# A change to a kernel

A Trainium2 kernel in Tile. Each change is traced through the code before it is run; then its result is given, and at the end why.

## The inputs

From the reference program:

~~~python
D_MODEL = 1024
BATCH = 1
SEQ = 512
DEPTH = 2
DEC_BATCH = 8
DEC_SEQ = 1
PAST_LEN = 1024
PAGE_SIZE = 128
N_A = DEPTH // 2
N_B = DEPTH - N_A
MEM_TOKENS = 256
MEM_HEADS = 4
MEM_W = D_MODEL // 4
MEM_HD = MEM_W // MEM_HEADS
MIX_MAIN = D_MODEL - MEM_W
RET_HEADS = 6
RET_HD = MIX_MAIN // RET_HEADS
RET_CHUNK = 128
SWA_HEADS = 12
SWA_KV_HEADS = 4
SWA_HD = MIX_MAIN // SWA_HEADS
WINDOW = 128
D_FF = 4 * D_MODEL
EPS = 1e-6
kernel_name = 'yoco_retention_swa_sink_memory_decoder'
F32 = jnp.float32
_drawn_inputs = setup_inputs
def setup_inputs(seed: int = 0) -> dict:
    key = jax.random.key(seed)
    ks = jax.random.split(key, 24)
    nrm = lambda k, shape, s: s * jax.random.normal(k, shape, jnp.float32)
    gain = lambda k, shape: 1.0 + 0.02 * jax.random.normal(k, shape, jnp.float32)
    return {
        'x_prompt': nrm(ks[0], (BATCH, SEQ, D_MODEL), 1.0),
        'x_sample': nrm(ks[1], (DEC_BATCH, DEC_SEQ, D_MODEL), 1.0),
        'cache_mem_k': nrm(ks[2], (DEPTH, DEC_BATCH, MEM_TOKENS, MEM_HEADS, MEM_HD), 1.0),
        'cache_mem_v': nrm(ks[3], (DEPTH, DEC_BATCH, MEM_TOKENS, MEM_HEADS, MEM_HD), 1.0),
        'state_ret': nrm(ks[4], (N_A, DEC_BATCH, RET_HEADS, RET_HD, RET_HD), 0.3),
        'cache_swa_k': nrm(ks[5], (DEC_BATCH, WINDOW, SWA_KV_HEADS, SWA_HD), 1.0),
        'cache_swa_v': nrm(ks[6], (DEC_BATCH, WINDOW, SWA_KV_HEADS, SWA_HD), 1.0),
        'mem_prompt': nrm(ks[7], (BATCH, MEM_TOKENS, D_MODEL), 1.0),
        'norm_mix': gain(ks[8], (DEPTH, D_MODEL)),
        'w_in_a': nrm(ks[9], (N_A, D_MODEL, 4 * MIX_MAIN + MEM_W), D_MODEL ** -0.5),
        'w_out_a': nrm(ks[10], (N_A, MIX_MAIN + MEM_W, D_MODEL), (MIX_MAIN + MEM_W) ** -0.5),
        'w_in_b': nrm(ks[11], (N_B, D_MODEL, MIX_MAIN + MEM_W), D_MODEL ** -0.5),
        'w_out_b': nrm(ks[12], (N_B, MIX_MAIN + MEM_W, D_MODEL), (MIX_MAIN + MEM_W) ** -0.5),
        'attn_sinks': nrm(ks[13], (N_B, SWA_HEADS), 1.0),
        'norm_mem': gain(ks[14], (DEPTH, D_MODEL)),
        'w_mem_kv': nrm(ks[15], (DEPTH, D_MODEL, 2 * MEM_W), D_MODEL ** -0.5),
        'norm_kv': gain(ks[16], (D_MODEL,)),
        'w_kv': nrm(ks[17], (D_MODEL, 2 * SWA_KV_HEADS * SWA_HD), D_MODEL ** -0.5),
        'norm_mlp': gain(ks[18], (DEPTH, D_MODEL)),
        'w_up': nrm(ks[19], (DEPTH, D_MODEL, D_FF), D_MODEL ** -0.5),
        'w_down': nrm(ks[20], (DEPTH, D_FF, D_MODEL), D_FF ** -0.5),
        'norm_final': gain(ks[21], (D_MODEL,)),
    }
def setup_inputs(seed=0):
    import zlib
    import numpy as np
    out = dict(_drawn_inputs(seed))
    spreads = {}
    factors = {'attn_sinks': 2.854, 'norm_mem': 2.773, 'norm_kv': 7.772, 'norm_final': 7.513}
    for name, (base, spread) in spreads.items():
        noise = np.random.default_rng([zlib.crc32(name.encode()), seed]).standard_normal(out[name].shape)
        drawn = base * np.exp(spread * noise) if base else spread * noise
        out[name] = jnp.asarray(drawn.astype(out[name].dtype))
    for name, factor in factors.items():
        out[name] = (out[name] * factor).astype(out[name].dtype)
    return out
~~~

## The kernel

This version passes the check below. Parts that the changes do not touch are left out, as marked.

~~~python
import itertools
import math
from contextlib import ExitStack, contextmanager
from functools import partial
import numpy as np
import concourse.bacc as bacc
import concourse.bass as bass
import concourse.tile as tile
from concourse import mybir
from concourse.bass_utils import run_bass_kernel_spmd
F32 = mybir.dt.float32
F32R = mybir.dt.float32r
I32 = mybir.dt.int32
AF = mybir.ActivationFunctionType
ALU = mybir.AluOpType
AX = mybir.AxisListType
P = 128
D = 1024
KT = D // P
T = 512
NB = 8
TT = T + NB
HALVES = (slice(0, T // 2), slice(T // 2, TT))
EVEN = TT // 2
MEM = 256
RH = 6
NCH = T // P
SH = 12
FFG = 4
FK = 8
UK = KT // 2
EPS = 1e-6
NEG = -1e30
DK = P ** -0.5
SCALE = 64 ** -0.5
RS = -8192.0
ROLE_7 = ('mm', 'mm', 'ws')
BUFS_F = dict(blk=2, u=5, t=5, ws=2)
ROLE_D = ('wt', 'ot')
ORDER_F = "uddudduddudd"
ENG_UL = "vvvvvvvv"
ENG_T = "vvvp"
ENG_L = "vvpppvp"
ENG_R = dict(a='ppppvppv', m='pppppppv', f='pppppppv', b='vvvvvpvv', y='vppppppv')
ENG_B = "pvvvvvvv"
ENG_W = "pvppppvp"
BUFS_W = dict(wr=3, wh=3, wl=3)
BUFS_A = dict(blk=2, qkv=6, wp=2, mp=4, wpT=3, qw=1, kvs=1, ld=5)
BANKS = dict(mm=3, ws=2, wt=2, ot=1)
ORDER_A = "mhhhmhhhshkkhshkhshshkkkakhaakghhaghhhggghg"
ROLE_W = "mm"
BUFS_B = dict(blk=2, wp=3, mp=4, wpT=6, ld=5)
TAIL_P = (3, 5, 7)
STORES = ((1, 3, 5, 7), (0, 2, 4, 7))
KEEP = 4
POOL_W = (1, 4, 5)
POOL_N = (0, 1)
ORDER_B = "kasakkskasqqsaqwqwqwwqWwWWwWooSSSoSowWWowoWWoo"
def alibi_slopes(n):
    def pow2(m):
        start = 2.0 ** (-8.0 / m)
        return [start ** (i + 1) for i in range(m)]
    if math.log2(n).is_integer():
        s = pow2(n)
    else:
        c = 2 ** int(math.floor(math.log2(n)))
        s = pow2(c) + pow2(2 * c)[0::2][: n - c]
    return np.asarray(s, np.float32)
SLOPES = alibi_slopes(SH)
LOG_G = np.log1p(-(2.0 ** (-5.0 - np.arange(RH)))).astype(np.float32)
G1 = [float(x) for x in np.exp(LOG_G)]
GC = [float(x) for x in np.exp(np.float32(P) * LOG_G)]
def head_of(blk, half):
    return 6 * (blk // 3) + 3 * half + blk % 3
GAINS = ("mix0", "mix1", "mem0", "mem1", "kv", "mlp0", "mlp1", "final")
def constants():
    idx = np.arange(P, dtype=np.float32)
    diff = idx[None, :] - idx[:, None]
    dec = np.where(diff >= 0, np.exp(np.maximum(diff, 0)[None] * LOG_G[:, None, None]), 0.0)
    wq = np.exp((idx + 1.0)[None, :] * LOG_G[:, None])
    dist = idx[:, None] + P - np.arange(2 * P, dtype=np.float32)[None, :]
    sb = np.zeros((P, P + 1), np.float32)
    msk = np.zeros((P, 2, P), np.float32)
    for j in range(4):
        for h in range(SH):
            sb[32 * j + h] = -SLOPES[h] * (P - np.arange(P + 1, dtype=np.float32))
    for b in range(NB):
        msk[b, b // 4, 32 * (b % 4):32 * (b % 4) + 32] = 1.0
    groups = {
        "c": {"ident": np.eye(P), "ones": np.ones((P, 1))},
        "ca": {"decay": (dec * DK).transpose(1, 0, 2), "wq": np.broadcast_to(wq[None], (P, RH, P)),
               "wk": np.exp((P - 1.0 - idx)[:, None] * LOG_G[None, :]) * DK},
        "cb": {"nd": np.where((dist >= 0) & (dist <= P), -dist, NEG), "sbias": sb, "msk": msk},
    }
    return {g: {n: np.ascontiguousarray(a, np.float32).reshape(P, -1) for n, a in c.items()} for g, c in groups.items()}
CONSTS = constants()
def build(tc, d, o):
    nc = tc.nc
    with ExitStack() as ctx:
        pool = lambda name, bufs, **kw: ctx.enter_context(tc.tile_pool(name=name, bufs=bufs, **kw))
        cp = pool("cp", 1)
        wp = pool("wp", 1)
        hp = pool("hp", 11)
# ... lines 104 to 109 left out
        def phase(name, **tags):
            with tc.tile_pool(name=name, bufs=1) as w:
                now["w"], now["tags"] = w, tags
                yield
        def ps(name, role):
            return pp.tile([P, 512], F32, name=name, tag=role, bufs=banks[role])
        def half(name, dt=F32, shape=None):
            return hp.tile(shape or [P, 4, TT], dt, name=name, tag="half")
        def blk(name, shape=None, tag="blk", dt=F32):
            return now["w"].tile(shape or [P, TT], dt, name=name, tag=tag, bufs=now["tags"][tag])
        def ld(name, shape):
            return blk(name, shape, "ld")
        def engine(choice, i, turn=0):
            return nc.gpsimd if choice[len(choice) // 2 * (turn % 2) + i] == "p" else nc.vector
        def small(name, shape, tag=None):
            return sp.tile(shape, F32, name=name, tag=tag or name)
        f = lambda ap: ap.bitcast(F32)
        v2 = lambda ap: ap.rearrange("p (a b) -> p a b", a=2)
        class Pair:
            def __init__(self, name):
                self.name, self.t = name, {}
            def _at(self, part, kt):
                k = part, kt // 4
                if k not in self.t:
                    self.t[k] = half(f"{self.name}{part}{kt // 4}", F32R)
                return self.t[k][:, kt % 4, :]
            def hi(self, kt, sl=slice(0, TT), rows=slice(0, P)):
                return self._at("h", kt)[rows, sl]
            def lo(self, kt, sl=slice(0, TT), rows=slice(0, P)):
                return self._at("l", kt)[rows, sl]
            def put(self, kt, src, sl=slice(0, TT), rows=slice(0, P), eng=nc.vector):
                nc.scalar.copy(out=self.hi(kt, sl, rows), in_=src)
                eng.tensor_sub(out=self.lo(kt, sl, rows), in0=src, in1=f(self.hi(kt, sl, rows)))
        gains = cp.tile([P, len(GAINS), KT], F32, name="gains")
        sinks = cp.tile([P, SH + 1], F32, name="sinks")
        xs = cp.tile([P, KT, TT], F32, name="xs")
        x = [xs[:, kt, :] for kt in range(KT)]
        nc.sync.dma_start(out=gains, in_=d["gains"])
        def const(group, get):
            n = sum(a.shape[1] for a in CONSTS[group].values())
            t = get([P, n], F32, name=group)
            nc.sync.dma_start(out=t, in_=d[group])
            out, i = [], 0
            for a in CONSTS[group].values():
                out.append(t[:, i:i + a.shape[1]])
                i += a.shape[1]
            return out
        ident, ones = const("c", cp.tile)
        def gain(name, kt):
            return gains[:, GAINS.index(name), kt:kt + 1]
        def chunk(src, n, name, place=None, eng=nc.vector, by=None):
            raw = wp.tile([P, n], F32, name=f"{name}r", tag="wr", bufs=BUFS_W["wr"])
            wh, wl = place or (wp.tile([P, n], F32R, name=f"{name}{i}", tag=f"w{i}", bufs=BUFS_W[f"w{i}"]) for i in "hl")
            def fill(s=slice(0, n)):
                nc.sync.dma_start(out=raw[:, s], in_=src[:, s])
                if by:
                    w = raw.rearrange("p (k c) -> p k c", k=KT)
                    nc.gpsimd.tensor_tensor(out=w, in0=w, in1=gains[:, GAINS.index(by), :].unsqueeze(2).to_broadcast([P, KT, n // KT]),
                                            op=ALU.mult)
                nc.scalar.copy(out=wh[:, s], in_=raw[:, s])
                eng.tensor_sub(out=wl[:, s], in0=raw[:, s], in1=f(wh[:, s]))
            return (wh, wl), fill
        def weights(*args, **kw):
            w, fill = chunk(*args, **kw)
            fill()
            return w
        def part(name, s, role="mm"):
            return ps(f"{name}{s}", role)[:, :HALVES[s].stop - HALVES[s].start]
        def product(t, w, act, b, s, order, nb, k):
            wh, wl = w
            for kt in order:
                ws = slice((b * len(k) + kt) * P, (b * len(k) + kt + 1) * P)
                for m, (w, a) in enumerate(((wh, act.hi), (wh, act.lo), (wl, act.hi))):
                    nc.tensor.matmul(t, w[:, ws], a(kt, HALVES[s]), start=kt == k[0] and m == 0, stop=kt == k[-1] and m == 2)
        def project(src, act, name, order=range(KT), nb=1, by=None):
            w = weights(src, len(order) * nb * P, name, by=by)
            for b in range(nb):
                for s, ts in enumerate(HALVES):
                    t = part(f"{name}{b}", s)
                    product(t, w, act, b, s, order, nb, order)
                    yield b, ts, t
        def split(a, kt, g):
            nc.scalar.mul(out=a.hi(kt), in_=x[kt], mul=gain(g, kt))
            nc.vector.scalar_tensor_tensor(
                out=a.lo(kt), in0=x[kt], scalar=gain(g, kt), in1=f(a.hi(kt)), op0=ALU.mult, op1=ALU.subtract)
        def cut(op, j, src, eng):
            h, l = op[:, 0, j, :], op[:, 1, j, :]
            nc.scalar.copy(out=h, in_=src)
            eng.tensor_sub(out=l, in0=src, in1=f(h))
        def operands(name, g, scale):
            op, first = {}, {}
            left, right = slice(0, EVEN), slice(EVEN, TT)
            def combine(i, j, x0, x1, alu):
                t = blk(f"{name}t{i}{j}", [P, EVEN], "t")
                engine(ENG_T, (5, 7, 6, 4).index(i)).tensor_tensor(out=t, in0=x0, in1=x1, op=alu)
                put(i, j, t)
                return t
            def put(i, j, src):
                if i not in op:
                    op[i] = half(f"{name}{i}", F32R, [P, 2, UK, EVEN])
                cut(op[i], j, src, engine(ENG_L, i - 1))
            for kt in range(KT):
                j = kt % UK
                y = blk(f"{name}xg{kt}", tag="u")
                nc.vector.scalar_tensor_tensor(out=y, in0=x[kt], scalar=gain(g, kt), in1=scale, op0=ALU.mult, op1=ALU.mult)
                if kt < UK:
                    first[j] = y
                    put(1, j, y[:, left])
                    combine(5, j, y[:, right], y[:, left], ALU.subtract)
                else:
                    b11, b12, b21, b22 = first[j][:, left], first[j][:, right], y[:, left], y[:, right]
                    t = combine(7, j, b22, b12, ALU.subtract)
# ... lines 222 to 226 left out
        def times(t, w, op, more=False):
            nj = op.shape[2]
            for j in range(nj):
                c = slice(j * P, j * P + P)
                for m, (i, a) in enumerate(((0, 0), (0, 1), (1, 0))):
                    nc.tensor.matmul(t, w[i][:, c], op[:, a, j, :], start=not more and j == 0 and m == 0,
                                     stop=j == nj - 1 and m == 2, skip_group_check=more)
        def seven(src, op, u, name, turn):
            n = UK * P
            raw = [wp.tile([P, KT * P], F32, name=f"{name}r{i}", tag="wr", bufs=BUFS_W["wr"]) for i in range(2)]
# ... lines 237 to 240 left out
            def parts(ids, t):
                h, l = (wp.tile([P, KT * P], F32R, name=f"{name}{i}{ids[0]}", tag=f"w{i}", bufs=BUFS_W[f"w{i}"]) for i in "hl")
                c = slice(0, len(ids) * n)
                nc.scalar.copy(out=h[:, c], in_=t)
                engine(ENG_UL, (1, 5, 3, 4).index(ids[0]), turn).tensor_sub(out=l[:, c], in0=t, in1=f(h[:, c]))
                for i, k in enumerate(ids):
                    ws[k] = h[:, i * n:i * n + n], l[:, i * n:i * n + n]
            def total(i, x0, x1, alu):
                engine(ENG_W, i, turn).tensor_tensor(out=s[i], in0=x0, in1=x1, op=alu)
# ... lines 250 to 292 left out
        class Rms:
            def __init__(self, n, cw, name, tag, direct=False):
                self.n, self.cw, self.name, self.tag, self.direct = n, cw, name, tag, direct
                self.sums = [blk(f"{name}acc", [P, n], tag)]
            def add(self, kt, src):
                acc = self.sums[0]
                sq = acc if kt == 0 else blk(f"{self.name}sq{kt}", [P, self.n], self.tag)
                nc.scalar.square(out=sq, in_=src)
                if kt == KT - 1 and self.direct:
                    self.sums.append(sq)
                elif kt:
                    engine(ENG_R[self.name[0]], 0 if self.direct else kt).tensor_add(out=acc, in0=acc, in1=sq)
            def finish(self, before=None):
# ... lines 306 to 319 left out
                r = rp.tile([P, n], F32, name=f"{name}r", tag="rms")
# ... lines 321 to 323 left out
                    t = ps(f"{name}mt{i}", "wt")
# ... lines 325 to 329 left out
        def rms(name, tag="blk"):
            m = Rms(TT, TT // 5, name, tag)
            for kt in range(KT):
                m.add(kt, x[kt])
            return m
        def evac(out, ts, t, r, scale=1.0):
            nc.vector.scalar_tensor_tensor(out=out[:, ts], in0=t, scalar=scale, in1=r[:, ts], op0=ALU.mult, op1=ALU.mult)
        def normed(m, jobs):
            y, r = m.finish()
            for out, scale in jobs:
                nc.vector.scalar_tensor_tensor(out=out, in0=out, scalar=scale, in1=r, op0=ALU.mult, op1=ALU.mult)
            now["norm"] = y, r
            return r
        def first(m, jobs, scale=1.0, by=None):
            for src, act, name, out in jobs:
                for _, ts, t in project(src, act, name, by=by):
                    nc.scalar.copy(out=out[:, ts], in_=t)
            return normed(m, [(j[-1], scale) for j in jobs])
        def residual(mb, ts, t):
            nc.vector.tensor_add(out=x[mb][:, ts], in0=t, in1=x[mb][:, ts])
        memkv, memx, ca, cb = {}, {}, {}, {}
        def mem_load():
            t = half("memx", shape=[P, KT, MEM])
            nc.sync.dma_start(out=t, in_=d["memT"])
            memx["x"] = [t[:, kt, :] for kt in range(KT)]
        def mem_rms():
            m = Rms(MEM, P, "mem", "qkv")
            for kt in range(KT):
                m.add(kt, memx["x"][kt])
            rt, r = m.finish()
            memx["rt"] = now["w"].tile([P, 2], F32, name="mem_rt")
            memx["r"] = now["w"].tile([P, MEM], F32, name="mem_r")
            nc.vector.tensor_scalar(out=memx["rt"], in0=rt, scalar1=1.0 / RS, scalar2=None, op0=ALU.mult)
            nc.vector.tensor_copy(out=memx["r"], in_=r)
        def mem_kv(l):
# ... lines 365 to 374 left out
            kT = keep.tile([P, 2, MEM], F32, name=f"memk{l}")
            v = keep.tile([P, 2, MEM], F32, name=f"memv{l}")
# ... lines 377 to 400 left out
        def side_by_side(*pairs):
            last = None
            for pair in pairs:
                for m in reversed(pair):
                    i = m()
                    if last is not None:
                        tc.add_manual_dep(i.ins, last.ins.name, mybir.DependencyInfo(
                            mybir.DependencyClass.NoSync, mybir.DependencyReason.DATA), reason="side by side")
                    last = i
        def mem_attention(l, qm, out):
            kT, v = memkv[l]
            rows = [slice(0, 64), slice(64, P)]
            for bl in range(2):
                p = {}
                for qp in range(2):
                    s = [ps(f"ms{l}{bl}{hh}{qp}", "ws").rearrange("p (b m) -> p b m", b=2) for hh in range(2)]
                    side_by_side(*([partial(nc.tensor.matmul, s[hh][:, b, :], qm[bl][r, (2 * qp + b) * P:(2 * qp + b + 1) * P], kT[r, bl, :],
                                            start=True, stop=True) for hh, r in enumerate(rows)] for b in range(2)))
                    for hh in range(2):
                        t = p[hh, qp] = blk(f"p{l}{bl}{hh}{qp}", [P, 2, MEM], "mp")
                        nm, sm, ri = (small(n, [P, 2]) for n in ("nm", "sm", "ri"))
                        nc.vector.tensor_reduce(out=nm, in_=s[hh], axis=AX.X, op=ALU.max, negate=True)
                        for b in range(2):
                            nc.scalar.activation(out=t[:, b, :], in_=s[hh][:, b, :], func=AF.Exp,
                                                 bias=nm[:, b:b + 1], accum_out=sm[:, b:b + 1])
                        nc.vector.reciprocal(out=ri, in_=sm)
                        for b in range(2):
                            nc.vector.tensor_scalar(out=t[:, b, :], in0=t[:, b, :], scalar1=ri[:, b:b + 1], scalar2=None, op0=ALU.mult)
                yield
                pv = ps(f"mo{l}{bl}", "ot")
                for mh in range(2):
                    pT = []
                    for hh in range(2):
                        t = ps(f"mt{l}{bl}{hh}{mh}", "wt")
                        for qb in range(NCH):
                            nc.tensor.transpose(t[:, qb * P:qb * P + P], p[hh, qb // 2][:, qb % 2, mh * P:mh * P + P], ident)
                        pT.append(blk(f"mpT{l}{bl}{hh}{mh}", [P, T], "wpT"))
                        (nc.scalar.copy if hh else nc.vector.tensor_copy)(out=pT[hh], in_=t)
                    side_by_side([partial(nc.tensor.matmul, pv[r, :], v[:, mh, (2 * bl + hh) * 64:(2 * bl + hh) * 64 + 64], pT[hh],
                                          start=mh == 0, stop=mh == 1) for hh, r in enumerate(rows)])
                out.put(6 + bl, pv, slice(0, T))
                yield
        def mem_sample(l, qm, out):
            qdm = now["w"].tile([P, 2, NB, 32], F32, name="qdm")
            nc.gpsimd.memset(qdm, 0.0)
            for bl in range(2):
                for hh in range(2):
                    r = slice(64 * hh, 64 * hh + 64)
                    nc.vector.tensor_copy(out=qdm[r, bl, :, 2 * bl + hh], in_=qm[bl][r, T:TT])
            for g in range(2):
                s = ps(f"ss{l}{g}", "ws")[:, 0:MEM]
                for j in range(4):
                    kc = ld(f"kc{l}{g}{j}", [P, 2, MEM])
                    nc.sync.dma_start(out=kc, in_=d["mem_k"][l, :, 4 * g + j])
                    for bl in range(2):
                        nc.tensor.matmul(s[32 * j:32 * j + 32, :], qdm[:, bl, 4 * g + j, :], kc[:, bl, :],
                                         start=bl == 0, stop=bl == 1, tile_position=(0, 32 * j))
                p = blk(f"sp{l}{g}", [P, MEM], "wp")
                nm, sm, ri = (small(n, [P, 1]) for n in ("snm", "ssm", "sri"))
                nc.vector.tensor_reduce(out=nm, in_=s, axis=AX.X, op=ALU.max, negate=True)
                nc.scalar.activation(out=p, in_=s, func=AF.Exp, bias=nm, accum_out=sm)
                nc.vector.reciprocal(out=ri, in_=sm)
                nc.vector.tensor_scalar(out=p, in0=p, scalar1=ri, scalar2=None, op0=ALU.mult)
                yield
                t = ps(f"st{l}{g}", "wt")[:, 0:MEM]
                for mh in range(2):
                    nc.tensor.transpose(t[:, mh * P:mh * P + P], p[:, mh * P:mh * P + P], ident)
                pT = blk(f"spT{l}{g}", [P, 2, P], "wpT")
                nc.vector.tensor_copy(out=pT.rearrange("p a b -> p (a b)"), in_=t)
                ov = ps(f"sv{l}{g}", "ot")[:, 0:MEM]
                for j in range(4):
                    vc = ld(f"vc{l}{g}{j}", [P, 2, MEM])
                    nc.sync.dma_start(out=vc, in_=d["mem_v"][l, :, 4 * g + j])
                    for mh in range(2):
                        nc.tensor.matmul(ov[32 * j:32 * j + 32, :], pT[:, mh, 32 * j:32 * j + 32], vc[:, mh, :],
                                         start=mh == 0, stop=mh == 1, tile_position=(0, 32 * j))
                osb = blk(f"so{l}{g}", [P, MEM], "wp")
                nc.scalar.copy(out=osb, in_=ov)
                tv = ps(f"sx{l}{g}", "wt")[:, 0:MEM].rearrange("p (l j c) -> p l j c", l=2, j=4)
                for bl in range(2):
                    nc.tensor.transpose(tv[:, bl], osb[:, bl * P:bl * P + P], ident)
                res = small("mres", [P, 2, 4])
                for bl in range(2):
                    for hh in range(2):
                        r = slice(64 * hh, 64 * hh + 64)
                        nc.vector.tensor_copy(out=res[r, bl, :], in_=tv[r, bl, :, 2 * bl + hh])
                for bl in range(2):
                    out.put(6 + bl, res[:, bl, :], slice(T + 4 * g, T + 4 * g + 4))
                yield
        def retention(h, q, k, v, out):
            fl = lambda a: a.rearrange("p a b -> p (a b)")
            tok = [blk(f"{s}tok{h}", [P, NCH, P], "wp") for s in "kv"]
            for i, src in enumerate((k, v)):
                t = ps(f"rt{h}{i}", "wt")
                for n in range(NCH):
                    nc.tensor.transpose(t[:, n * P:n * P + P], src[:, n * P:n * P + P], ident)
                if i == 0:
                    nc.scalar.mul(out=fl(tok[0]), in_=t, mul=ca["wk"][:, h:h + 1])
                else:
                    nc.scalar.copy(out=fl(tok[1]), in_=t)
            ktok, vtok = tok
            qw = blk(f"qw{h}", [P, NCH - 1, P], "qw")
            nc.gpsimd.tensor_mul(out=qw, in0=q[:, P:T].rearrange("p (n q) -> p n q", q=P),
                                 in1=ca["wq"][:, h:h + 1, :].to_broadcast([P, NCH - 1, P]))
            t = ps(f"rs{h}", "ws")
            for n in range(NCH):
                cs = slice(n * P, n * P + P)
                nc.tensor.matmul(t[:, cs], k[:, cs], q[:, cs], start=True, stop=True)
            st = blk(f"sc{h}", [P, NCH, P], "wpT")
            nc.vector.tensor_mul(out=st, in0=t.rearrange("p (n q) -> p n q", n=NCH),
                                 in1=ca["decay"][:, h:h + 1, :].to_broadcast([P, NCH, P]))
            t = ps(f"rk{h}", "ws")
            for n in range(NCH):
                nc.tensor.matmul(t[:, n * P:n * P + P], ktok[:, n, :], vtok[:, n, :], start=True, stop=True)
            S = blk(f"S{h}", [P, NCH, P], "wpT")
            nc.vector.tensor_copy(out=S[:, 0, :], in_=t[:, 0:P])
            for n in range(1, NCH):
                nc.vector.scalar_tensor_tensor(out=S[:, n, :], in0=S[:, n - 1, :], scalar=GC[h],
                                               in1=t[:, n * P:n * P + P], op0=ALU.mult, op1=ALU.add)
            nc.gpsimd.dma_start(out=o["ret_p"][:, h, :], in_=S[:, NCH - 1, :])
            s0 = []
            ks = small("ks", [P, NB])
            nc.vector.tensor_scalar(out=ks, in0=k[:, T:TT], scalar1=DK, scalar2=None, op0=ALU.mult)
            for g in range(2):
                t = ps(f"rb{h}{g}", "wt").rearrange("p (b e) -> p b e", e=P)
                gs = slice(4 * g, 4 * g + 4)
                s0.append(ld(f"s0{h}{g}", [P, 4, P]))
                nc.sync.dma_start(out=s0[g], in_=d["S0"][:, h, gs])
                for j in range(4):
                    b = T + 4 * g + j
                    nc.tensor.transpose(t[:, j, :], v[:, b:b + 1].to_broadcast([P, P]), ident)
                kv = blk(f"kvs{h}{g}", [P, 4, P], "kvs")
                nc.vector.tensor_tensor(out=kv, in0=t, in1=ks[:, gs].unsqueeze(2).to_broadcast([P, 4, P]), op=ALU.mult)
                nc.vector.scalar_tensor_tensor(out=s0[g], in0=s0[g], scalar=G1[h], in1=kv, op0=ALU.mult, op1=ALU.add)
                nc.gpsimd.dma_start(out=o["ret_s"][:, h, gs], in_=s0[g])
            NG = NCH + 2
            to, ts = ps(f"ro{h}", "ot"), ps(f"rp{h}", "ws")
            for n in range(NCH):
                nc.tensor.matmul(to[:, n * P:n * P + P], st[:, n, :], vtok[:, n, :], start=True, stop=n == 0)
                if n:
                    nc.tensor.matmul(to[:, n * P:n * P + P], qw[:, n - 1, :], S[:, n - 1, :], start=False, stop=True)
            for b in range(NB):
                j, g = b % 4, b // 4
                nc.tensor.matmul(ts[32 * j:32 * j + 32, g * P:g * P + P], q[:, T + b:T + b + 1].to_broadcast([P, 32]),
                                 s0[g][:, j, :], start=True, stop=True, tile_position=(0, 32 * j))
            sl = lambda n: to[:, n * P:n * P + P] if n < NCH else ts[:, (n - NCH) * P:(n - NCH) * P + P]
            bs = small("bs", [P, NG, 6])
            mv = small("mv", [P, NG, 2])
# ... lines 549 to 551 left out
            a, y = (small(f"gn{i}", [P, NG]) for i in "ay")
            nc.vector.tensor_scalar(out=a, in0=mv[:, :, 1], scalar1=EPS, scalar2=None, op0=ALU.add)
            rsqrt(y, a)
            nc.vector.tensor_scalar(out=y, in0=y, scalar1=1.0 / RS, scalar2=None, op0=ALU.mult)
            on = blk(f"on{h}", [P, NCH, P], "wp"), blk(f"op{h}", [P, 2, P], "kvs")
            for n in range(NG):
                nc.vector.tensor_scalar(out=on[n // NCH][:, n % NCH, :], in0=sl(n), scalar1=mv[:, n, 0:1], scalar2=y[:, n:n + 1],
                                        op0=ALU.subtract, op1=ALU.mult)
            tx, ty = ps(f"rx{h}", "wt"), ps(f"ry{h}", "wt")
            for n in range(NG):
                nc.tensor.transpose((tx if n < NCH else ty)[:, (n % NCH) * P:(n % NCH) * P + P], on[n // NCH][:, n % NCH, :], ident)
            nc.scalar.copy(out=out[:, 0:T], in_=tx)
            nc.vector.tensor_copy(out=out[:, T:TT].rearrange("p (g j) -> p g j", g=2),
                                  in_=ty[:, 0:2 * P].rearrange("p (g j c) -> p g j c", g=2, j=4)[:, :, :, 0])
        def win_pair(kb, q, kT, vt, out, role):
            rows = [slice(0, 64), slice(64, P)]
            for qb in range(NCH):
                qs = slice(qb * P, qb * P + P)
                k0 = 0 if qb else P
                ks = slice((qb - 1) * P + k0, qb * P + P)
                kbs = range(k0 // P, 2)
                ot = ps(f"wo{kb}{qb}", "ot")
                s = [[ps(f"ws{kb}{qb}{hh}{i}", role if i else "ws").rearrange("p (b m) -> p b m", b=2) for i in range(2)]
                     for hh in range(2)]
                sv = [[s[hh][i // 2][:, i % 2, k0:] for i in range(3)] for hh in range(2)]
                side_by_side(*([partial(nc.tensor.matmul, sv[hh][i], q[3 * kb + i][r, qs], kT[r, ks], start=True, stop=True)
                                for hh, r in enumerate(rows)] for i in range(3)))
                p = blk(f"wp{kb}{qb}", [P, 6, 2 * P], "wp")
                pv = p[:, :, k0:]
                for j in range(6):
                    nc.vector.scalar_tensor_tensor(out=pv[:, j, :], in0=cb["nd"][:, k0:], scalar=float(SLOPES[6 * kb + j]),
                                                   in1=sv[j // 3][j % 3], op0=ALU.mult, op1=ALU.add)
                m, nm, sm, es = (small(f"w{i}", [P, 6]) for i in ("m", "nm", "sm", "es"))
                sk = sinks[:, 6 * kb:6 * kb + 6]
                nc.vector.tensor_reduce(out=m, in_=pv, axis=AX.X, op=ALU.max)
                nc.vector.tensor_max(out=m, in0=m, in1=sk)
                nc.vector.tensor_scalar(out=nm, in0=m, scalar1=-1.0, scalar2=None, op0=ALU.mult)
                nc.vector.tensor_sub(out=es, in0=sk, in1=m)
                nc.scalar.activation(out=es, in_=es, func=AF.Exp)
                for j in range(6):
                    nc.scalar.activation(out=pv[:, j, :], in_=pv[:, j, :], func=AF.Exp, bias=nm[:, j:j + 1],
                                         accum_out=sm[:, j:j + 1])
                nc.vector.tensor_add(out=sm, in0=sm, in1=es)
                nc.vector.reciprocal(out=sm, in_=sm)
                for j in range(6):
                    (nc.gpsimd if j % 3 in POOL_N else nc.vector).tensor_scalar(
                        out=pv[:, j, :], in0=pv[:, j, :], scalar1=sm[:, j:j + 1], scalar2=1.0, op0=ALU.mult, op1=ALU.mult)
                yield
                for kk in kbs:
                    pT = []
                    for hh in range(2):
                        t = ps(f"wt{kb}{qb}{hh}{kk}", "wt")
                        for i in range(3):
                            nc.tensor.transpose(t[:, i * P:i * P + P], p[:, 3 * hh + i, kk * P:kk * P + P], ident)
                        pT.append(blk(f"wpT{kb}{qb}{hh}{kk}", [P, 3 * P], "wpT"))
                        nc.scalar.copy(out=pT[hh], in_=t[:, 0:3 * P])
                    side_by_side([partial(nc.tensor.matmul, ot[r, 0:3 * P], vt[:, qb - 1 + kk, (2 * kb + hh) * 64:(2 * kb + hh) * 64 + 64],
                                          pT[hh], start=kk == k0 // P, stop=kk == 1) for hh, r in enumerate(rows)])
                for i in range(3):
                    out.put(3 * kb + i, ot[:, i * P:i * P + P], qs)
                yield
        def win_sample(q, kT, vs, out):
            for i in range(6):
                for hh in range(2):
                    r = slice(64 * hh, 64 * hh + 64)
                    nc.vector.tensor_copy(out=cb["qdw"][r, i // 3, :, head_of(i, hh)], in_=q[i][r, T:TT])
            tn = ps("wsn", "wt")[0:NB, 0:MEM]
            for i in range(2):
                nc.tensor.transpose(tn[:, i * P:i * P + P], vs[:, i, :], ident)
            vn = small("wvn", [NB, MEM])
            nc.vector.tensor_copy(out=vn, in_=tn)
            nc.gpsimd.dma_start(out=o["swa_vs"][P - 1], in_=vn)
            for g in range(2):
                s = ps(f"wss{g}", "ws")[:, 0:P + 1]
                for j2 in range(2):
                    b0 = 4 * g + 2 * j2
                    kc = ld(f"kwc{g}{j2}", [P, 2, 2, P + 1])
                    nc.sync.dma_start(out=kc[:, :, :, 0:P], in_=d["swa_k"][:, :, b0:b0 + 2])
                    for kb in range(2):
                        nc.vector.tensor_copy(out=kc[:, kb, :, P], in_=kT[kb][:, T + b0:T + b0 + 2])
                    nc.gpsimd.dma_start(out=o["swa_ks"][:, :, b0:b0 + 2], in_=kc[:, :, :, 1:P + 1])
                    for j in range(2 * j2, 2 * j2 + 2):
                        for kb in range(2):
                            nc.tensor.matmul(s[32 * j:32 * j + 32, :], cb["qdw"][:, kb, 4 * g + j, :], kc[:, kb, j % 2, :],
                                             start=kb == 0, stop=kb == 1, tile_position=(0, 32 * j))
                p = blk(f"wsp{g}", [P, P + 1], "wp")
                nc.vector.tensor_add(out=p, in0=s, in1=cb["sbias"])
                m, nm, sm, es = (small(f"ws{i}", [P, 1]) for i in ("m", "nm", "sm", "es"))
                sk = sinks[:, SH:SH + 1]
                nc.vector.tensor_reduce(out=m, in_=p, axis=AX.X, op=ALU.max)
                nc.vector.tensor_max(out=m, in0=m, in1=sk)
                nc.vector.tensor_scalar(out=nm, in0=m, scalar1=-1.0, scalar2=None, op0=ALU.mult)
                nc.scalar.activation(out=es, in_=nm, func=AF.Exp, bias=sk)
                nc.scalar.activation(out=p, in_=p, func=AF.Exp, bias=nm, accum_out=sm)
                nc.vector.tensor_add(out=sm, in0=sm, in1=es)
                nc.vector.reciprocal(out=sm, in_=sm)
                nc.vector.tensor_scalar(out=p, in0=p, scalar1=sm, scalar2=None, op0=ALU.mult)
                yield
                t = ps(f"wst{g}", "wt")
                nc.tensor.transpose(t[:, 0:P], p[:, 0:P], ident)
                nc.tensor.transpose(t[0:NB, P:2 * P], p[:, P:P + 1].to_broadcast([P, NB]), ident)
                pT = blk(f"wspT{g}", [P, P], "wpT")
                nc.scalar.copy(out=pT, in_=t[:, 0:P])
                pn = small("wpn", [NB, P])
                nc.vector.tensor_mul(out=pn, in0=t[0:NB, P:2 * P], in1=cb["msk"][0:NB, g, :])
                ov = ps(f"wso{g}", "ot")[:, 0:MEM]
                nc.tensor.matmul(ov, pn, vn, start=True, stop=False, skip_group_check=True)
                for j in range(4):
                    if j % 2 == 0:
                        b0 = 4 * g + j
                        vc = ld(f"vwc{b0}", [P, 2, MEM])
                        nc.sync.dma_start(out=vc, in_=d["swa_v"][:, b0:b0 + 2])
                        nc.gpsimd.dma_start(out=o["swa_vs"][0:P - 1, b0:b0 + 2], in_=vc[1:P])
                    nc.tensor.matmul(ov[32 * j:32 * j + 32, :], pT[:, 32 * j:32 * j + 32], vc[:, j % 2, :],
                                     start=False, stop=j == 3, tile_position=(0, 32 * j), skip_group_check=True)
                osb = blk(f"wsosb{g}", [P, MEM], "wp")
                nc.scalar.copy(out=osb, in_=ov)
                tv = ps(f"wsx{g}", "wt")[:, 0:MEM].rearrange("p (l j c) -> p l j c", l=2, j=4)
                for kb in range(2):
                    nc.tensor.transpose(tv[:, kb], osb[:, kb * P:kb * P + P], ident)
                res = small("wres", [P, 6, 4])
                for i in range(6):
# ... lines 674 to 679 left out
        def mlp(l, last):
# ... lines 681 to 684 left out
            def up(g, hid):
                for n in range(0, FK, 2):
                    u = [blk(f"u{l}{g}{n}{i}", tag="u") for i in range(2)]
                    seven([d["w_up"][l, g * FK + n + i] for i in range(2)], op, u, f"u{l}{g}{n}", n // 2)
                    if not r:
                        r.append(m.finish(before)[1])
                    for i in range(2):
                        nc.vector.scalar_tensor_tensor(out=u[i], in0=u[i], scalar=0.0, in1=r[0], op0=ALU.max, op1=ALU.mult)
                        nc.scalar.square(out=u[i], in_=u[i])
                        hid.put(n + i, u[i])
                    yield
            def down(g, hid):
                for mb in range(KT):
                    w = weights(d["w_down"][l, g, mb], FK * P, f"d{l}{g}{mb}")
                    for s, ts in enumerate(HALVES):
                        t = part(f"d{l}{g}{mb}", s, ROLE_D[s])
                        product(t, w, hid, 0, s, range(FK), 1, range(FK))
                        residual(mb, ts, t)
                    yield
            def down_last(g, hid):
# ... lines 705 to 709 left out
                for s, ts in enumerate(HALVES):
                    n = ts.stop - ts.start
                    m = Rms(n, n // 4, f"y{s}", "t", s == 1)
                    for mb in range(KT):
# ... lines 714 to 716 left out
                        m.add(mb, x[mb][:, ts])
                        nc.scalar.mul(out=x[mb][:, ts], in_=x[mb][:, ts], mul=gain("final", mb))
                        next(norm, None)
                    norm = final(m, s, ts)
                for _ in norm:
                    pass
            high = now["w"].tile([P, 4, 4, TT], F32R, name=f"hid{l}")
            def room(g):
                hid = Pair(f"hid{l}{g}")
                if g % 2:
                    hid.t.update({(part, i): high[:, 2 * j + i] for j, part in enumerate("hl") for i in range(2)})
                return hid
# ... lines 729 to 731 left out
            for g in range(1, FFG):
                run(ORDER_F, u=up(g, hids[g]), d=down(g - 1, hids[g - 1]))
            if last:
                down_last(FFG - 1, hids[FFG - 1])
            else:
                for _ in down(FFG - 1, hids[FFG - 1]):
                    pass
        def run(order, **work):
            for w in order:
                next(work[w], None)
            for w in work.values():
                for _ in w:
                    pass
        def layer_a():
            idle = blk("idle", [P, 512], "qkv").bitcast(mybir.dt.bfloat16)[:, 0:512]
            nc.vector.memset(idle, 0.0)
            t = ps("idle", "ot")
            for _ in range(10):
                nc.tensor.matmul(t, idle[:, 0:P], idle, start=True, stop=True)
# ... lines 751 to 756 left out
            chunks = [chunk(d["w_in_a"][i], D, f"qm{i}") for i in range(2)]
            acc = {(i, s): part(f"qm{i}", s, "ws" if i and s else "mm") for i in range(2) for s in range(2)}
            for kt in range(KT):
                if kt % 2 == 0:
# ... lines 761 to 764 left out
                for (i, s), t in acc.items():
                    product(t, chunks[i][0], a, 0, s, [kt], 1, range(KT))
            m = Rms(TT, TT // 5, "a", "qkv")
            for kt in range(KT):
                m.add(kt, x[kt])
            for (i, s), t in acc.items():
                nc.scalar.copy(out=qm[i][:, HALVES[s]], in_=t)
            r = normed(m, [(q, SCALE) for q in qm])
            decay, wq, ca["wk"] = const("ca", now["w"].tile)
# ... lines 774 to 776 left out
            def heads():
                for h in range(RH):
                    qkv = [blk(f"{s}{h}", tag="qkv") for s in "qkv"]
                    for i in range(3):
                        for _, ts, t in project(d["w_in_a"][2 + 3 * h + i], a, f"qkv{h}{i}"):
                            evac(qkv[i], ts, t, r)
                        if i < 2:
                            yield
                    retention(h, *qkv, oret[h])
                    yield
            def gate(h):
                gt = blk(f"gt{h}")
                for _, ts, t in project(d["w_in_a"][20 + h], a, f"ga{h}"):
                    evac(gt, ts, t, r, 0.5)
                th = blk(f"th{h}")
                nc.scalar.activation(out=th, in_=gt, func=AF.Tanh)
                nc.vector.scalar_tensor_tensor(out=gt, in0=th, scalar=1.0, in1=gt, op0=ALU.add, op1=ALU.mult)
                nc.vector.tensor_mul(out=gt, in0=gt, in1=oret[h])
                out.put(h, gt)
            def memory():
                mem_load()
                yield
                mem_rms()
                yield
            run(ORDER_A, h=heads(), g=(gate(h) for h in range(RH)), m=memory(), k=(step for l in range(2) for step in mem_kv(l)),
                s=mem_sample(0, qm, out), a=mem_attention(0, qm, out))
            for mb in range(KT):
                for _, ts, t in project(d["w_out_a"][mb], out, f"oa{mb}", [6, 7, 0, 1, 2, 3, 4, 5]):
                    residual(mb, ts, t)
        def layer_b():
            b = Pair("b")
            for kt in range(KT):
                b.put(kt, x[kt], eng=engine(ENG_B, kt))
            m = rms("b", "wp")
            r = None
            sb = now["w"].tile
            cb["qdw"] = sb([P, 2, NB, 32], F32, name="qdw")
            nc.gpsimd.memset(cb["qdw"], 0.0)
            cb["nd"], cb["sbias"], msk = const("cb", sb)
            cb["msk"] = msk.rearrange("p (g q) -> p g q", g=2)
            qb_ = [half(f"qb{i}") for i in range(2)]
            q = [qb_[i // 4][:, i % 4, :] for i in range(8)]
            qm = q[6:8]
            kvb = half("kvb", shape=[P, 4 * TT])
            kT = [kvb[:, i * TT:(i + 1) * TT] for i in range(2)]
            vt = kvb[:, 2 * TT:2 * TT + NCH * MEM].rearrange("p (n e) -> p n e", n=NCH)
            vT = [blk(f"vT{i}") for i in range(2)]
            vs = small("vs", [P, 2, NB])
            out = Pair("ob")
            def project_kv(i):
                for _, ts, t in project(d["w_kv"][i], b, f"kv{i}", by="kv"):
                    evac((kT + vT)[i], ts, t, r)
                if i == 1:
                    nc.gpsimd.dma_start(out=o["swa_kp"],
                                        in_=kvb[:, 0:2 * TT].rearrange("p (i t) -> p i t", i=2)[:, :, T - P:T])
                if i == 3:
                    for n in range(2):
                        t = ps(f"vtokp{n}", "wt")
                        for m in range(2):
                            for i in range(2):
                                nc.tensor.transpose(t[:, m * MEM + i * P:m * MEM + i * P + P],
                                                    vT[i][:, (2 * n + m) * P:(2 * n + m + 1) * P], ident)
                        nc.scalar.copy(out=vt[:, 2 * n:2 * n + 2, :].rearrange("p b e -> p (b e)"), in_=t)
                    nc.gpsimd.dma_start(out=o["swa_vp"], in_=vt[:, NCH - 1, :])
                    for i in range(2):
                        nc.vector.tensor_copy(out=vs[:, i, :], in_=vT[i][:, T:TT])
            def project_q(i):
                for _, ts, t in project(d["w_in_b"][i], b, f"qb{i}", by="mix1"):
                    evac(q[i], ts, t, r, SCALE)
            r = first(m, [(d["w_in_b"][6 + i], b, f"qb{6 + i}", qm[i]) for i in range(2)], SCALE, "mix1")
            src = lambda mb: (d["w_out_b"][mb], KT * P, f"ob{mb}")
            order = [6, 7, 0, 1, 2, 3, 4, 5]
            ahead = []
            def project_out(mb, s):
                if s == 0:
                    t = half(f"obw{mb}", F32R, [P, 2, KT * P]) if mb < KEEP else None
                    ahead.append(weights(*src(mb), t if t is None else [t[:, 0], t[:, 1]], nc.gpsimd if mb in POOL_W else nc.vector))
                t = part(f"ob{mb}", s)
                product(t, ahead[mb], out, 0, s, order, 1, order)
                residual(mb, HALVES[s], t)
            run(ORDER_B, k=(project_kv(i) for i in range(4)), q=(project_q(i) for i in range(6)),
                w=win_pair(0, q, kT[0], vt, out, ROLE_W), W=win_pair(1, q, kT[1], vt, out, ROLE_W),
                s=mem_sample(1, qm, out), S=win_sample(q, kT, vs, out), a=mem_attention(1, qm, out),
                o=(project_out(mb, 0) for mb in range(KEEP + 3)))
            for mb in range(KEEP + 3):
                project_out(mb, 1)
            for mb in range(KEEP + 3, KT):
                for _, ts, t in project(d["w_out_b"][mb], out, f"ob{mb}", order):
                    residual(mb, ts, t)
        def final(m, s, ts):
            r = m.finish()[1]
            for kt in range(KT):
                y = x[kt][:, ts]
                (nc.vector if s and kt not in TAIL_P else nc.gpsimd).tensor_mul(out=y, in0=y, in1=r)
                if kt in STORES[s]:
                    k = slice(max((i for i in STORES[s] if i < kt), default=-1) + 1, kt + 1)
                    nc.sync.dma_start(out=o["yT"][:, k, ts], in_=xs[:, k, ts])
                yield
        with phase("A", **BUFS_A):
            layer_a()
        with phase("FA", **BUFS_F):
            mlp(0, False)
        with phase("B", **BUFS_B):
            layer_b()
        with phase("FB", **BUFS_F):
            mlp(1, True)
OUTS = {
    "yT": (P, KT, TT), "ret_p": (P, RH, P), "ret_s": (P, RH, NB, P), "swa_kp": (P, 2, P), "swa_vp": (P, MEM),
    "swa_ks": (P, 2, NB, P), "swa_vs": (P, NB, MEM), "mem_k": (2, P, 2, MEM), "mem_v": (2, P, 2, MEM),
}
def _fm(a):
    return a.T.reshape(-1, P, a.shape[0]).transpose(1, 0, 2)
def _tiles(w, n=P):
    k, m = w.shape
    return w.reshape(k // P, P, m // n, n).transpose(2, 1, 0, 3).reshape(m // n, P, -1)
def kernel(**inputs):
    i = {k: np.asarray(v) for k, v in inputs.items()}
    heads = [head_of(b, s) for b in range(6) for s in range(2)]
    cols = np.concatenate([np.arange(64 * h, 64 * h + 64) for h in heads] + [np.arange(768, 1024)])
    blocks_a = [24, 25] + [j * 6 + h for h in range(RH) for j in range(3)] + list(range(18, 24))
    g = {"mix0": i["norm_mix"][0], "mix1": i["norm_mix"][1], "mem0": i["norm_mem"][0], "mem1": i["norm_mem"][1],
         "kv": i["norm_kv"], "mlp0": i["norm_mlp"][0], "mlp1": i["norm_mlp"][1], "final": i["norm_final"]}
    sinks = np.zeros((P, SH + 1), np.float32)
    sinks[:, :SH] = i["attn_sinks"][0][None]
    for j in range(4):
        sinks[32 * j:32 * j + SH, SH] = i["attn_sinks"][0]
# ... lines 903 to 925 left out
    for n, a in arrays.items():
        feed[f"in_{n}"] = np.ascontiguousarray(a)
        d[n] = nc.dram_tensor(f"in_{n}", a.shape, F32, kind="ExternalInput").ap()
    for n, s in OUTS.items():
        o[n] = nc.dram_tensor(f"out_{n}", s, F32, kind="ExternalOutput").ap()
# ... lines 931 to 933 left out
    z = {n: np.asarray(res[f"out_{n}"]) for n in OUTS}
    y = z["yT"].transpose(2, 1, 0).reshape(TT, D)
    return (
        np.ascontiguousarray(y[:T]).reshape(1, T, D),
# ... lines 938 to 948 left out
~~~

## The check

Each version is built for the chip and then run in the instruction-level simulator with its race detector on. The run must end, and the outputs must be finite and agree with the reference within bounds. A version can fail by a data race, a semaphore race, a deadlock, NaN or inf, wrong values, a read of memory that it has not written, or a refusal by the build. The simulator fills memory that was never written with NaN and refuses most reads of bytes that still belong to an earlier tile. Tile gives a tile its slot at its first write; tiles of one tag take their slots in the order in which the code first writes them, while other ready work may be reordered; a deadlock over slots is found when the kernel is built.

## Change 1, to the kernel above

~~~diff
--- before.py
+++ after.py
@@ -54,8 +54,8 @@
 STORES = ((1, 3, 5, 7), (0, 2, 4, 7))
 KEEP = 4
 POOL_W = (1, 4, 5)
-POOL_N = (0, 1)
-ORDER_B = "kasakkskasqqsaqwqwqwwqWwWWwWooSSSoSowWWowoWWoo"
+ACT_N = (2, 5)
+ORDER_B = "kaksqaqsqwakwswkwaqwswqwqWwWSWSWoWoSWoSWoWooo"
 def alibi_slopes(n):
     def pow2(m):
         start = 2.0 ** (-8.0 / m)
@@ -594,8 +594,10 @@
                 nc.vector.tensor_add(out=sm, in0=sm, in1=es)
                 nc.vector.reciprocal(out=sm, in_=sm)
                 for j in range(6):
-                    (nc.gpsimd if j % 3 in POOL_N else nc.vector).tensor_scalar(
-                        out=pv[:, j, :], in0=pv[:, j, :], scalar1=sm[:, j:j + 1], scalar2=1.0, op0=ALU.mult, op1=ALU.mult)
+                    if j in ACT_N:
+                        nc.scalar.mul(out=pv[:, j, :], in_=pv[:, j, :], mul=sm[:, j:j + 1])
+                    else:
+                        nc.vector.tensor_scalar(out=pv[:, j, :], in0=pv[:, j, :], scalar1=sm[:, j:j + 1], scalar2=None, op0=ALU.mult)
                 yield
                 for kk in kbs:
                     pT = []
@@ -824,22 +826,21 @@
             vs = small("vs", [P, 2, NB])
             out = Pair("ob")
             def project_kv(i):
+                dst = kT[i] if i < 2 else vT[i - 2]
                 for _, ts, t in project(d["w_kv"][i], b, f"kv{i}", by="kv"):
-                    evac((kT + vT)[i], ts, t, r)
+                    evac(dst, ts, t, r)
                 if i == 1:
                     nc.gpsimd.dma_start(out=o["swa_kp"],
                                         in_=kvb[:, 0:2 * TT].rearrange("p (i t) -> p i t", i=2)[:, :, T - P:T])
+                if i > 1:
+                    t = ps(f"vtokp{i}", "wt")
+                    for n in range(NCH):
+                        nc.tensor.transpose(t[:, n * P:n * P + P], dst[:, n * P:n * P + P], ident)
+                    e = (i - 2) * P
+                    nc.scalar.copy(out=vt[:, :, e:e + P], in_=t.rearrange("p (n e) -> p n e", n=NCH))
+                    nc.vector.tensor_copy(out=vs[:, i - 2, :], in_=dst[:, T:TT])
                 if i == 3:
-                    for n in range(2):
-                        t = ps(f"vtokp{n}", "wt")
-                        for m in range(2):
-                            for i in range(2):
-                                nc.tensor.transpose(t[:, m * MEM + i * P:m * MEM + i * P + P],
-                                                    vT[i][:, (2 * n + m) * P:(2 * n + m + 1) * P], ident)
-                        nc.scalar.copy(out=vt[:, 2 * n:2 * n + 2, :].rearrange("p b e -> p (b e)"), in_=t)
                     nc.gpsimd.dma_start(out=o["swa_vp"], in_=vt[:, NCH - 1, :])
-                    for i in range(2):
-                        nc.vector.tensor_copy(out=vs[:, i, :], in_=vT[i][:, T:TT])
             def project_q(i):
                 for _, ts, t in project(d["w_in_b"][i], b, f"qb{i}", by="mix1"):
                     evac(q[i], ts, t, r, SCALE)
@@ -854,7 +855,7 @@
                 t = part(f"ob{mb}", s)
                 product(t, ahead[mb], out, 0, s, order, 1, order)
                 residual(mb, HALVES[s], t)
-            run(ORDER_B, k=(project_kv(i) for i in range(4)), q=(project_q(i) for i in range(6)),
+            run(ORDER_B, k=(project_kv(i) for i in (0, 2, 1, 3)), q=(project_q(i) for i in range(6)),
                 w=win_pair(0, q, kT[0], vt, out, ROLE_W), W=win_pair(1, q, kT[1], vt, out, ROLE_W),
                 s=mem_sample(1, qm, out), S=win_sample(q, kT, vs, out), a=mem_attention(1, qm, out),
                 o=(project_out(mb, 0) for mb in range(KEEP + 3)))
~~~

### Trace

1. Hunks in order.
 - Constants: `POOL_N` goes, `ACT_N = (2, 5)` arrives, and `ORDER_B` is a new string.
 - `win_pair`: normalising `pv[:, j, :]` moves to ScalarE for j = 2, 5 and to VectorE otherwise. It touches `p` (tag `wp`, 3 slots) and `sm`.
 - `project_kv`: `dst` replaces `(kT + vT)[i]`. The token-major transpose runs per feature block, using one `wt` bank, `vt`, `vs` and `vT`.
 - `run`: the k generator visits 0, 2, 1, 3.

2. New operands. `nc.scalar.mul(out=pv[:, j, :], in_=pv[:, j, :], mul=sm[:, j:j + 1])` takes a [P, 1] per-partition multiplier in SBUF. The Trainium skill's ScalarE page says that scale may be a per-partition pointer operand. Input and output are the same fp32 SBUF bytes in the same order, so nothing shifts under the read. The VectorE form is one SBUF tensor and one pointer scalar, all at partition 0. `sm` is final after `nc.vector.reciprocal(out=sm, in_=sm)`, and the Exp writes of `pv` come earlier in the code. Tile orders both. For j = 0..5, j = 2 and 5 go to ScalarE and 0, 1, 3, 4 to VectorE: six blocks, each scaled once. The dropped `scalar2=1.0` multiply was an identity. The only printed use of `POOL_N` goes with the hunk.

3. The transpose: are the same values placed in the same spots? Old: for n = 0, m = 1, i = 1, the transpose of `vT[1][:, 128:256]` lands at columns 384:512 of t and is copied to `vt[:, 1, 128:256]`. New: for i = 3, `dst = vT[1]`. With n = 1 it goes to `t[:, 128:256]`, and with e = 128 the copy puts it in `vt[:, 1, 128:256]`. First trip, i = 2, n = 0: `vT[0][:, 0:128]` to `vt[:, 0, 0:128]`. Last, i = 3, n = 3: to `vt[:, 3, 128:256]`. These agree. The Python `e` does not enter the rearrange string. Copy shapes are [128, 4, 128] on both sides. t is 512 fp32, 2 KiB, one whole bank, and all four slices are written before the copy. ScalarE may read PSUM, and each transpose writes its own columns, so nothing accumulates.

4. `dst` for i = 0, 2, 1, 3 is kT[0], vT[0], kT[1], vT[1], the same tiles as `(kT + vT)[i]`. `vs[:, 0, :]` comes from vT[0] and `vs[:, 1, :]` from vT[1], as before. vT has tag `blk` with two slots and no other printed user in this phase, so both fit.

5. DMAs out. `swa_kp` goes at i == 1, third in the order; kT[0] was written on the first trip and kT[1] just before. `swa_vp` goes at i == 3, the fourth, when both halves of `vt[:, 3, :]` are written. Both read complete data.

6. Order counted by hand, positions from 1.
 - k: 1, 3, 12, 16 (kv0, kv2, kv1, kv3).
 - a: 2, 6, 11, 18. s: 4, 8, 14, 21.
 - q: 5, 7, 9, 19, 23, 25.
 - w: 10, 13, 15, 17, 20, 22, 24, 27.
 - W: 26, 28, 30, 32, 34, 37, 40, 42.
 - S: 29, 31, 36, 39. o: 33, 35, 38, 41, 43, 44, 45.
 The total is 45, and each count matches the printed generator: four yields in `a`, eight in each window pair, seven `project_out`.

7. Does w read anything early? w1 at 10 reads `q[3 * kb + i]`, q0..q2, written at 5, 7, 9, and `kT[0]` from 1. w2 at 13 reads `vt[:, 0, (2 * kb + hh) * 64 ...]`: with kb = 0, hh = 0, 1 that is columns 0:64 and 64:128, all from kv2 at 3. Columns 128:256 are unwritten until 16, but w never reads them. A middle trip, w6 at 22, qb = 2, reads vt chunks 1 and 2, columns 0:128. All are written.

8. W and S. W1 at 26 needs q3..q5 (19, 23, 25) and kT[1] (12). W2 at 28 reads vt columns 128:256 from 16. S1 at 29 reads all six q, both kT and both halves of `vs`, the last from 16. Closed.

9. Does the first `o` at 33 read `out` too early? `project_out(0, 0)` reads tokens 0:256 of all eight blocks. Blocks 6, 7 come from a2 and a4, the latter at 18. Blocks 0..2 for qb 0, 1 come from w2 and w4 (13, 17). Blocks 3..5 come from W2 and W4 (28, 32). W4 is one position ahead of the first o, which is tight but sufficient. Tokens 256:520 are read only by `project_out(mb, 1)` after `run`, which drains every generator.

10. Slots of `wp` (3): could four live tiles wait on each other? s1 to s2: `sp`, then `so`. w1 to w2: one. From s3 at 14 `sp1` stays live; w3 makes two, and w4 frees one. w5 makes two again, and s4 at 21 adds `so`: at most three. w7 at 24 and W1 at 26: two; w8 frees one, W2 the other. S1 and W3: two, S2 adds `wsosb`: at most three. W4 frees. W5, S3: two; W6 frees; S4, W7, W8 stay below three. No fourth is needed.

11. `half` (11): b 4, qb 2, kvb 1, out 4 fill it. `obw0..3` need four slots; b's last readers are q5 at 25 and kv3 at 16, before 33. `wh` and `wl` (3): mb 4, 5, 6 hold three from 43, 44, 45. No projection follows inside `run`, and project_out(4, 1) precedes the project for mb 7. `mp`: a1 and a2 hold four, freed before a3. No cycle.

12. PSUM. In `win_pair`, `ot` is obtained before the yield but first written after it, so its slot is taken in the second step. `a4` and `s4` each start and finish their `ot` tile within one step, so the single bank passes along in code order. Scores use two `ws` and two of three `mm` within one step. The new `wt` tile is read and released inside project_kv.

13. Races in kvb: kv3 writes vt columns 128:256 while w may still read columns 0:128, and kv1 writes kT[1] while w reads kT[0]. These bytes are disjoint, and Tile tracks tile accesses; any extra edge points from earlier to later code. Small tags such as `wsm` live only within one step.

14. Left-out lines of `finish`, `win_sample` and others are not altered by the change and are not guessed at. The riskiest new access is w2's read of vt with only half the values projected; it closes on `(0, 2, 1, 3)` together with `e = (i - 2) * P`. The second is the first `o`, closed by W4 at 32. No fault was found, so the forecast is a pass.

Verdict before the run: it passes the check (chance of passing: 92 in 100).

### Result

The version passed the check. It also gave the right result on a Trainium2 chip.

## Why change 1 passed

A near version read memory that it had not written, or went out of bounds:

~~~text
RuntimeError: Attempt to read data for sbuf tensor obh0_8601 (id: 888) accessed memory that's potentially conflicting with
  - hid02l1_5950 (line 117, 
~~~

From that version to this one:

~~~diff
--- before.py
+++ after.py
@@ -56,5 +56,5 @@
 POOL_W = (1, 4, 5)
 ACT_N = (2, 5)
-ORDER_B = "kaksqaqsqwakwswkwaqwswqwqWwWSWoSWoSWoSWoWoWoo"
+ORDER_B = "kaksqaqsqwakwswkwaqwswqwqWwWSWSWoWoSWoSWoWooo"
 def alibi_slopes(n):
     def pow2(m):
~~~

The easiest place to break is the first `o` in `ORDER_B`. `project_out(0, 0)` multiplies `out` over `HALVES[0]`, tokens 0:256, for all eight blocks. Blocks 3 to 5 get tokens 128:256 only from W's fourth step, where `out.put(3 * kb + i, ot[:, i * P:i * P + P], qs)` runs with kb = 1, qb = 1. In the passing string W steps 1 to 4 are at positions 26, 28, 30 and 32, and the first `o` is at 33. Every byte that it reads is written by then.

The near version differs only in this string. Its third W is at 30, its first `o` at 31 and its fourth W at 33. Code order therefore placed the read of block 3, which lies in `obh0`, before its write of tokens 128:256. The product order 6, 7, 0, 1, 2, 3 meets block 3 first. The message fits: `obh0_8601` against `hid02l1_5950`, an earlier tile whose bytes were still there. The exact matmul is likely, since the message names only the tiles.

The rule: a tile's dependencies follow the order of the code, so a read written before its producer does not wait for it; here it met bytes of an earlier tile, and the simulator refused the read. The other edits keep the same values: the vt halves land in the same columns, and w reads only columns 0:128 before kv3 at 16.

The trace in hindsight. Step 9 decided it: it counted W4 at 32 and the first `o` at 33, the exact margin that the near version lost. One statement in it is false: "Tokens 256:520 are read only by `project_out(mb, 1)` after `run`". The `project` call for mb 7 also walks both `HALVES` and reads them, likewise after `run`, so the conclusion stands. Step 13's sentence on small tags holds for `wsm` but is too wide: `vs` and `wvn` also come from `small` and are read in later steps than the ones that write them; the printed code makes each once in this phase, so the conclusion stands. The counts in step 6 recount correctly to 45.

Step 6's four S steps and step 10's slot counts for S rest partly on left-out lines of `win_sample`. Step 13's claim that any extra edge points "from earlier to later code" was not shown from a line. The pass settles slots, build and simulated values; the chip run separately gave the right result.

To carry over. When an order string interleaves generators, number its positions and check that the step which puts the last block and token range read by a consumer, here W's fourth, stands before the consumer's first step.
